# A change to a kernel

A Trainium2 kernel in Tile. Each change is traced through the code before it is run; then its result is given, and at the end why.

## The inputs

From the reference program:

~~~python
D_MODEL = 1024
BATCH = 1
SEQ = 512
DEPTH = 1
CHUNK = 64
Q_BLOCK = 128
CONV_DIM = D_MODEL // 2
CONV_WIDTH = 3
N_HEADS = 8
NOPE_DIM = 64
ROPE_DIM = 32
V_DIM = 64
Q_LORA = 384
KV_LORA = 256
ROPE_THETA = 10000.0
D_FF = 2816
PLE_DIM = 256
EPS = 1e-6
QK_DIM = NOPE_DIM + ROPE_DIM
SPLIT_SIZES = (CONV_DIM, CONV_DIM, CONV_DIM, Q_LORA, KV_LORA, ROPE_DIM, D_MODEL, D_MODEL)
N_IN = CONV_DIM * 3 + Q_LORA + KV_LORA + ROPE_DIM + 2 * D_MODEL
DEPTH_2 = 2
N_MIXERS = 3
EXPAND = 2
D_INNER = EXPAND * D_MODEL
GLA_HEADS = 4
GLA_DK = D_MODEL // GLA_HEADS
GLA_DV = D_INNER // GLA_HEADS
GLA_RANK = 16
GLA_GATE_NORM = 16.0
GLA_CHUNK = 64
DSA_HEADS = 16
DSA_HEAD_DIM = D_INNER // DSA_HEADS
IDX_HEADS = 8
IDX_DIM = 64
TOPK_MAX = 256
ATTN_SCALE = DSA_HEAD_DIM ** -0.5
INDEX_SCALE = (IDX_HEADS ** -0.5) * (IDX_DIM ** -0.5)
CONV_WIDTH_2 = 31
ROPE_THETA_2 = 500000.0
DSA_ROT_DIM = DSA_HEAD_DIM // 4
IDX_ROT_DIM = IDX_DIM // 4
ALPHA = (2 * DEPTH_2) ** 0.25
NORM_EPS = 1e-5
def setup_inputs(seed=0):
    out = dict(first_inputs(seed))
    for name, value in second_inputs(seed + 1).items():
        if name != "x":
            out[name + "_2"] = value
    return out
def setup_inputs(seed=0):
    import zlib
    import numpy as np
    out = dict(_drawn_inputs(seed))
    spreads = {}
    factors = {'g_q_lat': 8.0,
     'g_kv_lat': 7.359,
     'b_ffn_conv': 7.149,
     'gla_b_a_2': 7.194,
     'gla_gn_g_2': 8.0}
    for name, (base, spread) in spreads.items():
        noise = np.random.default_rng([zlib.crc32(name.encode()), seed]).standard_normal(out[name].shape)
        drawn = base * np.exp(spread * noise) if base else spread * noise
        out[name] = __import__('jax').numpy.asarray(drawn.astype(out[name].dtype))
    for name, factor in factors.items():
        out[name] = (out[name] * factor).astype(out[name].dtype)
    return out
~~~

## The kernel

This version passes the check below. Parts that the changes do not touch are left out, as marked.

~~~python
from contextlib import ExitStack, contextmanager
import numpy as np
import concourse.bass as bass
import concourse.tile as tile
from concourse import mybir
F32 = mybir.dt.float32
F32R = mybir.dt.float32r
I32 = mybir.dt.int32
BF16 = mybir.dt.bfloat16
U32 = mybir.dt.uint32
AF = mybir.ActivationFunctionType
OP = mybir.AluOpType
AX = mybir.AxisListType
S = 512
D = 1024
NB = 4
DC = D // 128
D_FF = 2816
FC = D_FF // 128
EPS = 1e-6
LN_EPS = 1e-5
ALPHA = 4.0 ** 0.25
QK_SCALE = 96.0 ** -0.5
ATTN_SCALE = 128.0 ** -0.5
INDEX_SCALE = (8 ** -0.5) * (64 ** -0.5)
TOPK = 128
NEG = -1.0e30
FILL = -3.0e38
FULL = slice(0, S)
HALVES = (slice(0, S // 2), slice(S // 2, S))
TAKEN = -3.3e38
AHEAD = 40
ORDER = mybir.DependencyInfo(mybir.DependencyClass.NoSync, mybir.DependencyReason.DATA)
ORDERED = "ordered"
WBUFS = 8
TMP = 6
VEC = {}
# ... lines 38 to 43 left out
NVEC = _n
CON = {}
# ... lines 46 to 50 left out
NCON = _n
# ... lines 52 to 66 left out
    i1 = np.concatenate([inv1, inv1])
# ... lines 68 to 81 left out
def program(tc, a, out, upto=99):
    nc = tc.nc
    top = ExitStack()
    wp = top.enter_context(tc.tile_pool(name="wp", bufs=4, reuse_waits="tile"))
    cp = top.enter_context(tc.tile_pool(name="cp", bufs=1, reuse_waits="tile"))
    sp = top.enter_context(tc.tile_pool(name="sp", bufs=2, reuse_waits="tile"))
    pp = top.enter_context(tc.tile_pool(name="pp", bufs=1, space=bass.MemoryType.PSUM))
    pe = nc.tensor
    class Engine:
        def __init__(self, eng):
            self.eng, self.last = eng, None
        def __getattr__(self, name):
            f = getattr(self.eng, name)
            def call(*args, **kw):
                r = f(*args, **kw).ins
                if ORDERED in self.state:
                    if self.last is not None:
                        tc.add_manual_dep(r, self.last.name, ORDER, reason="order of the program")
                    self.last = r
            return call
# ... lines 102 to 104 left out
    def ordered():
        act.last = dve.last = None
        Engine.state.add(ORDERED)
        yield
        Engine.state.clear()
    top.enter_context(tc.manual_schedule(engines={mybir.EngineType.PE}))
    BUFS = {"mm": 3, "s": 2, "t": 2, "o": 1}
    def bank(tag):
        return pp.tile([128, S], F32, name="ps_" + tag, tag=tag, bufs=BUFS[tag])
    def tmp(name, dt=F32):
        return sp.tile([128, S], dt, name=name, tag="tmp", bufs=TMP)
    def f32v(x):
        return x.bitcast(F32)
    def copy(o_, i_, scale=1.0):
        act.activation(o_, i_, AF.Copy, scale=scale)
    def sub(o_, x, y):
        dve.tensor_tensor(o_, x, y, op=OP.subtract)
    def mul(o_, x, y):
        dve.tensor_tensor(o_, x, y, op=OP.mult)
    def add(o_, x, y):
        dve.tensor_tensor(o_, x, y, op=OP.add)
    def split(hi, lo, src, g=None):
        if g is None:
            copy(hi, src)
            sub(lo, src, f32v(hi))
        else:
            copy(hi, src, scale=g)
            dve.scalar_tensor_tensor(lo, src, g, f32v(hi), op0=OP.mult, op1=OP.subtract)
    class Slab:
        def __init__(self, ap, cols):
            self.cols, self.parts = cols, []
            self.step = 512 if cols % 384 else 384
            self.raw = wp.tile([128, 1024], F32, name="raw", tag="raw", bufs=4)
            with tc.high_priority(offset=AHEAD):
                nc.sync.dma_start(self.raw[:, :cols], ap)
        def split(self, n=2):
            for c in range(len(self.parts) * self.step, self.cols, self.step)[:n]:
                n = min(self.step, self.cols - c)
                hi = wp.tile([128, 512], F32R, name="whi", tag="whi", bufs=WBUFS)
                lo = wp.tile([128, 512], F32R, name="wlo", tag="wlo", bufs=WBUFS)
                with tc.high_priority(offset=AHEAD):
                    copy(hi[:, :n], self.raw[:, c:c + n])
                    sub(lo[:, :n], self.raw[:, c:c + n], f32v(hi[:, :n]))
                self.parts.append((hi, lo))
            return self
        def __call__(self, c, m):
            i, o = c // self.step, c % self.step
            assert o + m <= self.step
            return tuple(t_[:, o:o + m] for t_ in self.parts[i])
    def slab(ap, cols):
        return Slab(ap, cols).split()
    def part(ps, w, off, xs, m=128, k0=0, k1=None, cs=FULL):
        n = len(xs)
        for k in range(k0, n if k1 is None else k1):
            hi, lo = w(off + m * k, m)
            rh, rl = (t_[:, cs] for t_ in xs[k])
            pe.matmul(ps[:m, cs], hi, rh, start=(k == 0), stop=False)
            pe.matmul(ps[:m, cs], hi, rl, start=False, stop=False)
            pe.matmul(ps[:m, cs], lo, rh, start=False, stop=(k == n - 1))
    def proj(w, off, xs, m=128, tag="mm", cs=FULL):
        ps = bank(tag)
        part(ps, w, off, xs, m, cs=cs)
        return ps[:, cs]
    def proj_abreast(tiles, xs, tags=("mm", "mm", "mm")):
        pss = [bank(tag) for tag, _ in zip(tags, tiles)]
        for k in range(len(xs)):
            for ps, (w, off, m) in zip(pss, tiles):
                part(ps, w, off, xs, m, k, k + 1)
        return pss
    def mm3(ps, terms):
        n = len(terms)
        for i, ((lh, ll), (rh, rl)) in enumerate(terms):
            pe.matmul(ps, lh, rh, start=(i == 0), stop=False)
            pe.matmul(ps, lh, rl, start=False, stop=False)
            pe.matmul(ps, ll, rh, start=False, stop=(i == n - 1))
    class Stream:
        def __init__(self, steps=()):
            self.steps = list(steps)
        def run(self, n=1):
            for _ in range(min(n, len(self.steps))):
                self.steps.pop(0)()
        def drain(self):
            self.run(len(self.steps))
    drp = top.enter_context(tc.tile_pool(name="drp", bufs=1, space=bass.MemoryType.DRAM))
    vec = cp.tile([128, NVEC], F32, name="vec")
    nc.scalar.dma_start(vec, a["vec"])
    con = cp.tile([128, CON["decay"]], F32, name="con")
    con2 = cp.tile([128, NCON - CON["inv"]], F32, name="con2")
# ... lines 193 to 195 left out
    ones = cp.tile([128, 1], F32, name="ones")
    dve.memset(ones, 1.0)
    def vcol(name, i):
        return vec[:, VEC[name] + i:VEC[name] + i + 1]
    def ccol(name, i):
        j = CON[name] - CON["inv"] + i
        return con2[:, j:j + 1]
    X = cp.tile([128, DC, S], F32, name="X")
    XH = cp.tile([128, DC, S], F32R, name="XH")
    XL = cp.tile([128, DC, S], F32R, name="XL")
    xs = [(XH[:, c, :], XL[:, c, :]) for c in range(DC)]
    class Acc:
        def __init__(self, name):
            self.t = sp.tile([128, S], F32, name="acc_" + name, tag="acc", bufs=2)
            self.begun = set()
        def begin(self, cs):
            new = not self.begun & {cs.start, "all"}
            self.begun.add("all" if cs == FULL else cs.start)
            return new
        def add(self, src, cs=FULL):
            if self.begin(cs):
                dve.tensor_copy(self.t[:, cs], src)
            else:
                add(self.t[:, cs], self.t[:, cs], src)
        def square(self, src, cs=FULL):
            if self.begin(cs):
                act.activation(self.t[:, cs], src, AF.Square)
                return lambda: None
            q = tmp("sq")[:, cs]
            act.activation(q, src, AF.Square)
            return lambda: add(self.t[:, cs], self.t[:, cs], q)
        def add_square(self, src, cs=FULL):
            self.square(src, cs)()
        def total(self, ps, c, blocks=range(NB)):
            for i, b in enumerate(blocks):
                pe.matmul(ps[:, c + i:c + i + 1], self.t[:, b * 128:(b + 1) * 128], ones, start=True, stop=True)
    def small(name, w=NB):
        return sp.tile([128, w], F32, name=name, tag=name, bufs=2)
    def rsqrt(v, name, w=NB):
        y = small(name, w)
        t = small(name + "_t", w)
        steps = [lambda: dve.tensor_scalar(y.bitcast(I32), v.bitcast(I32), 1, None, op0=OP.logical_shift_right),
                 lambda: dve.tensor_scalar(y.bitcast(I32), y.bitcast(I32), -1.0, float(0x5F3759DF), op0=OP.mult,
                                           op1=OP.add)]
        steps += [lambda: dve.scalar_tensor_tensor(t, y, -0.5, v, op0=OP.mult, op1=OP.mult),
                  lambda: mul(t, t, y),
                  lambda: dve.scalar_tensor_tensor(y, t, 1.5, y, op0=OP.add, op1=OP.mult)] * 3
        return y, steps
    def rms(acc, n, eps, name, blocks=range(NB), tag="t", steps=None):
        w = len(blocks)
        ps = bank(tag)
        acc.total(ps, 0, blocks)
        v = small(name + "_v", w)
        y, more = rsqrt(v, name, w)
        more = [lambda: dve.tensor_scalar(v, ps[:, 0:w], 1.0 / n, eps, op0=OP.mult, op1=OP.add)] + more
        if steps is None:
            run(more)
        else:
            steps += more
        return y
    def run(steps):
        for f in steps:
            f()
    def spread(*rs):
        ps = bank("t")
        cols = [r[:, b:b + 1] for r in rs for b in range(r.shape[1])]
        for b, r in enumerate(cols):
            pe.matmul(ps[:, b * 128:(b + 1) * 128], r.to_broadcast([128, 128]), ident, start=True, stop=True)
        return ps
    def seam(tail, stats, norm, fills, ws, xs_, ms=(128, 128, 128)):
        blocks = (range(0, NB // 2), range(NB // 2, NB))
        for t_ in tail:
            t_(HALVES[0])
        tail[0](HALVES[1])
        steps = []
        r = stats(blocks[0], steps)
        run(steps)
        for t_ in tail[1:]:
            t_(HALVES[1])
        for w in ws:
            w.split(1)
        ps_ = spread(*r)
        fills = list(fills)
        c0, kb = max(len(fills) - 2, 1), round(9.5 - 4 / 3 * len(fills))
        pss = [bank(tag) for tag in ("s", "s", "mm")]
        steps = []
        def some(n=1):
            run(steps[:n])
            del steps[:n]
        def chunks(cs, ps_, after):
            late = []
            for c in range(DC):
                now, then = norm(c, cs, ps_)
                for f in now:
                    f()
                    some()
                run(late)
                some()
                late = then
                after(c)
            run(late)
        def abreast(k0, k1, cs):
            for k in range(k0, k1):
                for p_, w, m in zip(pss, ws, ms):
                    part(p_, w, 0, xs_, m, k, k + 1, cs)
        def after_a(c):
            nonlocal r
            if fills:
                fills.pop(0)()
            if c == 1:
                r = stats(blocks[1], steps)
            if c0 <= c < c0 + len(ws):
                ws[c - c0].split(1)
        with ordered():
            chunks(HALVES[0], ps_, after_a)
            some(len(steps))
            abreast(0, kb, HALVES[0])
            ps_ = spread(*r)
            abreast(kb, DC, HALVES[0])
            chunks(HALVES[1], ps_, lambda c: None)
            abreast(0, DC, HALVES[1])
        return pss
    def pt_view(t_, t):
        v = t_[:, t * 128:(t + 1) * 128]
        return bass.AP(tensor=v.tensor, offset=v.offset, ap=[v.ap[0], [384, t + 1], [1, 128]])
    def pt_tiles(pool, bufs, w=1664):
        hi = pool.tile([128, w], F32R, name="pthi", tag="pthi", bufs=bufs)
        lo = pool.tile([128, w], F32R, name="ptlo", tag="ptlo", bufs=bufs)
        for t_ in (hi, lo):
            nc.gpsimd.memset(t_[:, 1408:1536].bitcast(F32), 0.0)
        return hi, lo
    def pt_terms(pt, j):
        c0 = min(j, 2) * 128
        return c0, tuple(t_[:, j * 384 + c0:j * 384 + S] for t_ in pt)
    def weighted(ps, m, vs, pt):
        for j in range(NB):
            c0, r = pt_terms(pt, j)
            vh, vl = vs[j]
            for i, (l_, r_) in enumerate(((vh, r[0]), (vh, r[1]), (vl, r[0]))):
                pe.matmul(ps[:m, c0:], l_, r_, start=(j == 0 and i == 0), stop=(j == NB - 1 and i == 2))
    def soft_exp(p_, src, scale, nb, sm):
        act.activation(p_, src, AF.Exp, bias=nb, scale=scale, accum_out=sm)
        dve.reciprocal(sm, sm)
        dve.tensor_scalar(p_, p_, sm, None, op0=OP.mult)
    def soft_t(p_, t, pt):
        n = (t + 1) * 128
        ps = bank("t")
        for j in range(t + 1):
            pe.transpose(ps[:, j * 128:(j + 1) * 128], p_[:, j * 128:(j + 1) * 128], ident)
        pv = ps[:, :n].rearrange("p (j c) -> p j c", c=128)
        hi, lo = pt_view(pt[0], t), pt_view(pt[1], t)
        copy(hi, pv)
        sub(lo, pv, f32v(hi))
    def angles(dst, pos, i):
        ang, n_ = tmp("ang"), tmp("turn")
        magic = 12582912.0
        dve.tensor_scalar(ang, pos, ccol("inv", i), None, op0=OP.mult)
        dve.tensor_scalar(n_, ang, float(np.float32(1 / (2 * np.pi))), ccol("off", i), op0=OP.mult, op1=OP.add)
        dve.tensor_scalar(n_, n_, magic, None, op0=OP.add)
        dve.tensor_scalar(n_, n_, magic, None, op0=OP.subtract)
        for c in COS_STEPS:
            dve.scalar_tensor_tensor(ang, n_, -c, ang, op0=OP.mult, op1=OP.add)
        dve.tensor_scalar(ang, ang, ccol("offpi", i), 3.1415925, op0=OP.add, op1=OP.min)
        dve.tensor_scalar(ang, ang, -3.1415925, None, op0=OP.max)
        act.activation(dst, ang, AF.Sin)
    class Emb:
        def __init__(self, name, pt_ap, w_ap):
            self.name, self.pt_ap, self.w_ap = name, pt_ap, w_ap
            self.E, self.away = None, {}
        def load(self, pool):
            self.w = {}
            self.x = []
            for k in range(2):
                pr = tmp("pr")
                nc.sync.dma_start(pr, self.pt_ap[:, k * S:(k + 1) * S])
                h_ = pool.tile([128, S], F32R, name=f"{self.name}h{k}", bufs=1)
                l_ = pool.tile([128, S], F32R, name=f"{self.name}l{k}", bufs=1)
                split(h_, l_, pr)
                self.x.append((h_, l_))
        def hold(self, pool):
            self.E = pool.tile([128, DC, S], F32, name="E" + self.name, bufs=1)
            for i, d in self.away.items():
                nc.sync.dma_start(self.E[:, i, :], d)
        def steps(self, *tiles):
            ws = {j: slab(self.w_ap[j // 2][:, j % 2 * 512:j % 2 * 512 + 512], 512)
                  for j in sorted({i // 2 for i in tiles})}
            return [lambda i=i: self.tile(i, ws[i // 2]) for i in tiles]
        def step(self, *tiles):
            run(self.steps(*tiles))
        def tile(self, i, w):
            ps = proj(w, (i % 2) * 256, self.x)
            if self.E is None:
                t_ = tmp("eaway")
                copy(t_, ps)
                self.away[i] = drp.tile([128, S], F32, name=f"{self.name}d{i}", bufs=1)
                nc.sync.dma_start(self.away[i], t_)
            else:
                copy(self.E[:, i, :], ps)
    def pool(stack, name, side=None, bufs=1):
        return stack.enter_context(tc.tile_pool(name=name, bufs=bufs, reuse_waits="tile", side=side))
    emb1 = Emb("e1", a["pT"], a["w_ple_proj"])
    emb2 = Emb("e2", a["p2T"][0], a["ple_w"][0])
    LAST, LAST_OUT = 3, 6
    FILLS = (0, 1, 2, 3, 4, 5), (), (3, 4, 5, 6), (2, 3, 4), (5, 6, 7)
# ... lines 400 to 406 left out
    for c0, c1 in ((0, 1), (1, 2), (2, 4), (4, 6), (6, 8)):
        with tc.high_priority(offset=AHEAD):
# ... lines 409 to 413 left out
    acc = Acc("x")
    for c in range(DC):
        acc.add_square(X[:, c, :])
    QNH = ap_.tile([128, 3, S], F32R, name="QNH")
    QNL = ap_.tile([128, 3, S], F32R, name="QNL")
    KVH = ap_.tile([128, 2, S], F32R, name="KVH")
    KVL = ap_.tile([128, 2, S], F32R, name="KVL")
    accq, acck = Acc("q"), Acc("kv")
    for i, ps in enumerate(proj_abreast([(lambda c, m, i=i: w_first[c // 128](128 * i, m), 0, 128)
                                         for i in range(3)], xs)):
# ... lines 424 to 426 left out
        ps = proj(slab(w_in[i], 1024), 0, xs, tag="s")
# ... lines 428 to 431 left out
    CV = [X[:, 4 + c, :] for c in range(4)]
    r_u2 = small("ru2")
    mul(r_u2, r_u, r_u)
    def latent(acc_, n, name):
        ps_ = bank("t")
        acc_.total(ps_, 0)
        v = small(name + "_v")
        dve.scalar_tensor_tensor(v, ps_[:, 0:NB], 1.0 / n, r_u2, op0=OP.mult, op1=OP.mult)
        dve.tensor_scalar(v, v, EPS, None, op0=OP.add)
        r, steps = rsqrt(v, name)
        run(steps)
        o_ = small(name + "_r")
        mul(o_, r, r_u)
        return o_
    kr = proj(slab(w_in[2], 1024), 0, xs)
    copy(rub, spread(r_u))
    rub2 = ap_.tile([128, S], F32, name="rub2")
# ... lines 449 to 464 left out
    KT, QT = ([tuple(ap_.tile([128, S], F32R, name=f"{n}{p}{par}") for p in "hl") for par in range(2)]
# ... lines 466 to 479 left out
    mkq = ap_.tile([1, 128], BF16, name="mkq")
    mkk = ap_.tile([1, 128], BF16, name="mkk")
# ... lines 482 to 487 left out
        def c_half(k0, k1):
            if k0 == 0:
                st["ps"] = bank("mm")
                st["w"] = slab(w_in[3 + 3 * c], 1024)
            part(st["ps"], st["w"], 0, xs, 128, k0, k1)
            if k1 == DC:
                st["ac"] = tmp("ac")
                copy(st["ac"], st["ps"])
# ... lines 496 to 510 left out
        def b_half(k0, k1):
            if k0 == 0:
                st["ps"] = bank("mm")
                st["w"] = slab(w_in[5 + 3 * c], 1024)
            part(st["ps"], st["w"], 0, xs, 128, k0, k1)
            if k1 == DC:
                mul(CV[c], st["ps"], CV[c])
# ... lines 518 to 523 left out
    VH = ap_.tile([128, NB, 512], F32R, name="VH")
    VL = ap_.tile([128, NB, 512], F32R, name="VL")
    wv = slab(a["w_kv_v"], 1024)
    for b in range(NB):
        ps = bank("s" if b % 2 else "mm")
# ... lines 529 to 532 left out
    OBH = m1.tile([128, 4, S], F32R, name="OBH")
    OBL = m1.tile([128, 4, S], F32R, name="OBL")
    WQ, PR, MX = {}, {}, {}
    def mla_k(p):
        ps_ = proj(slab(a["w_kv_k"][:, p * 256:(p + 1) * 256], 256), 0, kvn)
        kf = tmp("kf")
        mul(kf, ps_, rkb)
        for par in range(2):
            r = slice(64 * par, 64 * par + 64)
            split(KT[par][0][r, :], KT[par][1][r, :], kf[r, :])
    def mla_q(h):
        if h % 2 == 0:
            WQ[0] = slab(a["w_q_up"][h // 2], 768)
        ps_ = proj(WQ[0], (h % 2) * 384, qn)
        qf = tmp("qf")
        mul(qf, ps_, TO if h % 2 else TE)
        split(QT[h % 2][0], QT[h % 2][1], qf)
    def mla_s(h, t):
# ... lines 551 to 556 left out
        ps_ = bank("s")
# ... lines 558 to 564 left out
        p_ = PR[h, t] = ap_.tile([128, n], F32, name=f"p{t}", tag=f"p{t}")
        soft_exp(p_, ps_[:, :n], srq[:, t:t + 1], nb, sm)
    def mla_av(h, pt):
        ps_ = bank("o")
        par, p = h % 2, h // 2
        m = 64 * (par + 1)
        weighted(ps_, m, [(VH[:, j, p * 128:p * 128 + m], VL[:, j, p * 128:p * 128 + m]) for j in range(NB)], pt)
        o = slice(64 * par, 64 * par + 64)
        split(OBH[o, p, :], OBL[o, p, :], ps_[o, :])
# ... lines 574 to 604 left out
    CH = mx_.tile([128, 4, S], F32R, name="CH")
    CL = mx_.tile([128, 4, S], F32R, name="CL")
    M1 = my_.tile([128, DC, S], F32, name="M1")
    MH = mx_.tile([128, DC, S], F32R, name="MH")
    ML = mx_.tile([128, DC, S], F32R, name="ML")
# ... lines 610 to 615 left out
    for half, (name, src) in enumerate((("w_a_out", ca), ("w_b_out", ob))):
        for i in range(DC):
# ... lines 618 to 621 left out
            if i % 2 == 0:
                wo = slab(a[name][i // 2], 1024)
            ps = proj(wo, (i % 2) * 512, src)
            if half == 0:
                mul(M1[:, i, :], ps, g)
            else:
                mul(g, ps, g)
                add(g, g, M1[:, i, :])
                split(MH[:, i, :], ML[:, i, :], g)
    ms = [(MH[:, c, :], ML[:, c, :]) for c in range(DC)]
    for c in range(DC):
        nc.sync.dma_start(X[:, c, :], xin[:, c * S:(c + 1) * S])
    def post_norm(tail, y, acc_, gname, pre, fills, ws, xs_, ms=(128, 128, 128)):
        nacc = Acc("n") if pre else None
        sums = []
        def norm(c, cs, ps_):
            t_ = tmp("pn")[:, cs]
            x_, h_, l_ = (b_[:, c, cs] for b_ in (X, XH, XL))
            g_ = vcol(pre, c) if pre else None
            def first():
                dve.scalar_tensor_tensor(t_, y[:, c, cs], vcol(gname, c), ps_[:, HALVES[0]], op0=OP.mult, op1=OP.mult)
            def second():
                add(x_, x_, t_)
                copy(h_, x_, 1.0 if g_ is None else g_)
                if pre:
                    sums.append(nacc.square(x_, cs))
            def last():
                if g_ is None:
                    sub(l_, x_, f32v(h_))
                else:
                    dve.scalar_tensor_tensor(l_, x_, g_, f32v(h_), op0=OP.mult, op1=OP.subtract)
                if pre:
                    sums.pop(0)()
            return (first, second), (last,)
        pss = seam(tail, lambda bs, steps: [rms(acc_, D, EPS, "rp", bs, "o", steps)], norm, fills, ws, xs_, ms)
        return pss, nacc
    def rows(w_ap, i0, i1, xs_, pss=(), tags=()):
        for i, ps_ in enumerate(pss):
            yield i, ps_
        for n, i in enumerate(range(i0 + len(pss), i1)):
            yield i, proj(slab(w_ap[i], 1024), 0, xs_, tag=tags[n] if n < len(tags) else "mm")
    def tail_of(w_ap, tiles, xs_, drain, cols=1024):
        ws = [slab(w_ap[i], cols) for i in tiles]
        return [lambda cs, i=i, w=w: drain(i, proj(w, 0, xs_, cs=cs), cs) for i, w in zip(tiles, ws)]
    def first_of(w_ap):
        return [Slab(w_ap[i], 1024) for i in range(3)]
    Y = M1
    acc = Acc("y")
    def drain_o(i, ps, cs=FULL):
        acc.add_square(ps, cs)
        copy(Y[:, i, cs], ps)
    pss = proj_abreast([(slab(a["w_o"][i], 1024), 0, 128) for i in range(3)], ms)
    for i, ps in rows(a["w_o"], 0, DC - LAST, ms, pss, ("s", "s")):
        drain_o(i, ps)
    tail = tail_of(a["w_o"], range(DC - LAST, DC), ms, drain_o)
    mxs.close()
    emb1.hold(pool(phe, "ple", "right"))
    pss, acc = post_norm(tail, Y, acc, "g_mix_post", "g_ffn_pre", emb1.steps(*FILLS[0]),
                         first_of(a["w_ffn_up"]), xs)
    ph.close()
    def finish():
        for c in range(DC):
            nc.sync.dma_start(out[:, c * S:(c + 1) * S], X[:, c, :])
        top.close()
# ... lines 686 to 690 left out
    Y = fp.tile([128, DC, S], F32, name="Y")
    RU = fp.tile([128, S], F32, name="RU")
    def conv_f(i, ps_):
        s_ = fp.tile([128, S], F32, name="up", tag="up", bufs=2)
        mul(s_, ps_, RU)
        t_ = tmp("upt")
        act.activation(t_, s_, AF.Identity, bias=vcol("b_ffn", i), scale=vcol("conv_ffn", 88 + i))
        dve.scalar_tensor_tensor(t_[:, 1:], s_[:, :S - 1], vcol("conv_ffn", 44 + i), t_[:, 1:],
                                 op0=OP.mult, op1=OP.add)
        dve.scalar_tensor_tensor(t_[:, 2:], s_[:, :S - 2], vcol("conv_ffn", i), t_[:, 2:],
                                 op0=OP.mult, op1=OP.add)
        return t_
    fs, gts = {}, {}
    ups = rows(a["w_ffn_up"], 0, 2 * FC, xs, pss, ("mm", "mm", "o"))
    first = [next(ups) for _ in range(4)]
    r = rms(acc, D, EPS, "rf")
    first.append(next(ups))
    copy(RU, spread(r))
    first.append(next(ups))
    def f_tile(k):
        if k >= FC:
            return
        for j in range(2):
            i, ps_ = first.pop(0) if first else next(ups)
            t_ = conv_f(i, ps_)
            if j == 0:
                gt = t_
                act.activation(gt, gt, AF.Gelu_apprx_tanh)
        mul(t_, t_, gt)
        fs[k] = tuple(fp.tile([128, S], F32R, name="f" + n_, tag="f" + n_, bufs=9) for n_ in "hl")
        split(fs[k][0], fs[k][1], t_)
    groups = ((0, 8), (8, 15), (15, 22))
    nacc = Acc("f")
    f_tile(0)
    for gi, (k0, k1) in enumerate(groups):
# ... lines 726 to 729 left out
        n = (k1 - k0) * 128
        last = gi == len(groups) - 1
        def drain_f(i, ps, cs=FULL):
            if gi == 0:
                copy(Y[:, i, cs], ps)
            else:
                add(Y[:, i, cs], ps, Y[:, i, cs])
                if last:
                    nacc.add_square(Y[:, i, cs], cs)
        pss = proj_abreast([(slab(wd[i], n), 0, 128) for i in range(3)], fx)
        for i in range(DC - LAST if last else DC):
            drain_f(i, pss[i] if i < 3 else proj(slab(wd[i], n), 0, fx, tag="s" if i < 5 else "mm"))
    tail = tail_of(wd, range(DC - LAST, DC), fx, drain_f, n)
    pe2 = ExitStack()
    emb2.load(pool(pe2, "ple2x", "right"))
    pss, _ = post_norm(tail, Y, nacc, "g_ffn_post", None, emb1.steps(6, 7) + emb2.steps(0, 1, 2),
                       first_of(a["w_ple_gate"]), xs)
    ph.close()
    if upto < 3:
        phe.close()
        return finish()
    E_ = emb1.E
    nacc = Acc("e")
    def drain_e(i, ps, cs=FULL):
        g = tmp("pg")[:, cs]
        act.activation(g, ps, AF.Sigmoid)
        mul(E_[:, i, cs], E_[:, i, cs], g)
        nacc.add_square(E_[:, i, cs], cs)
    for i, ps in rows(a["w_ple_gate"], 0, DC - LAST, xs, pss):
        drain_e(i, ps)
    pss, _ = post_norm(tail_of(a["w_ple_gate"], range(DC - LAST, DC), xs, drain_e), E_, nacc, "g_ple_post", None,
                       emb2.steps(*FILLS[2]),
                       [Slab(a["gla_a"], 768)] + [Slab(a["gla_qk"][j], 1024) for j in range(2)],
                       xs, (96, 128, 128))
    pe2.close()
    phe.close()
    if upto < 4:
        return finish()
    def ln_ple(layer, tail, s1, s2, emb, last, fills):
        E_ = emb.E
        def stats(bs, steps):
            ps_ = bank("o")
            s1.total(ps_, 0, bs)
            s2.total(ps_, 2, bs)
            mv = small("ln_mv")
            mu, v = mv[:, 0:2], mv[:, 2:4]
            m2, v2, nm = (small("ln_" + n_, 2) for n_ in ("m2", "v", "nm"))
            r, more = rsqrt(v2, "ln_r", 2)
            steps += [lambda: dve.tensor_scalar(mv, ps_[:, 0:4], 1.0 / D, None, op0=OP.mult),
                      lambda: mul(m2, mu, mu),
                      lambda: sub(v, v, m2),
                      lambda: dve.tensor_scalar(v2, v, 0.0, LN_EPS, op0=OP.max, op1=OP.add)]
            steps += more
            steps.append(lambda: dve.scalar_tensor_tensor(nm, mu, -1.0, r, op0=OP.mult, op1=OP.mult))
            return r, nm
        def norm(c, cs, ps_):
            x_, h_, l_ = (b_[:, c, cs] for b_ in (X, XH, XL))
            t_ = tmp("pn")[:, cs]
            g_, b_ = vcol("ln_g", 8 * layer + c), vcol("ln_b", 8 * layer + c)
            def second():
                add(t_, ps_[:, HALVES[1]], t_)
                act.activation(h_, t_, AF.Identity, bias=b_, scale=g_)
                act.activation(x_, t_, AF.Identity, bias=b_, scale=g_)
            return (lambda: mul(t_, ps_[:, HALVES[0]], x_), second), (lambda: sub(l_, x_, f32v(h_)),)
        w_ap = a["ple_gate_w"][layer]
        pss = seam(tail, stats, norm, fills, first_of(w_ap), xs)
        for i, ps_ in rows(w_ap, 0, DC, xs, pss):
            g_ = tmp("pg")
            act.activation(g_, ps_, AF.Sigmoid)
            mul(g_, g_, E_[:, i, :])
            add(X[:, i, :], X[:, i, :], g_)
            if last:
                nc.sync.dma_start(out[:, i * S:(i + 1) * S], X[:, i, :])
        if not last:
            for i in range(DC):
                split(XH[:, i, :], XL[:, i, :], X[:, i, :])
    WO = {}
    def w_out(name, grp, i, ts, sums=None, cs=FULL):
        if i % 2 == 0 and cs.start == 0:
            WO[name, i] = slab(a[name][4 * grp + i // 2], 1024)
        ps_ = proj(WO[name, i - i % 2], (i % 2) * 512, ts, cs=cs)
        x_ = X[:, i, cs]
        if grp == 0:
            dve.scalar_tensor_tensor(x_, x_, ALPHA, ps_, op0=OP.mult, op1=OP.add)
        else:
            add(x_, ps_, x_)
        if sums:
            sums[0].add(x_, cs)
            sums[1].add_square(x_, cs)
    def w_out_tail(name, ts, sums):
        for i in range(DC - LAST_OUT):
            w_out(name, 3, i, ts, sums)
        return [lambda cs, i=i: w_out(name, 3, i, ts, sums, cs) for i in range(DC - LAST_OUT, DC)]
    ph = ExitStack()
    gp = pool(ph, "gla")
    gqs = ExitStack()
    gq = pool(gqs, "glaq")
    dech = gq.tile([128, 384], F32R, name="dech")
    dec = tmp("dec")[:, 0:384]
    nc.sync.dma_start(dec, a["con"][:, CON["decay"]:CON["decay"] + 384])
    copy(dech, dec)
    W2 = gq.tile([128, 1024], F32R, name="W2")
    for c in range(0, 1024, S):
        w2r = tmp("w2r")
        nc.sync.dma_start(w2r[0:96, :], a["gla_w2"][:, c:c + S])
        copy(W2[0:96, c:c + S], w2r[0:96, :])
        sub(W2[32:64, c:c + S], w2r[32:64, :], f32v(W2[32:64, c:c + S]))
    AS = gq.tile([128, S], F32R, name="AS")
    upper = gq.tile([128, 128], U32, name="upper")
    jp = gq.tile([128, 128], F32, name="jp")
# ... lines 840 to 842 left out
    for i in range(2):
        t_ = gq.tile([128, 128], F32, name=f"diag{i}")
        nc.gpsimd.memset(t_, 0.0)
        dg.append(t_)
    GH, GL, EX, VS, ZS, PTS, TS, QKS, GACC, VW = ({} for _ in range(10))
    def gla_decay(h, b):
        if b == 0:
            GH[h] = gq.tile([128, NB, 256], F32R, name="GH", tag="GH")
            GL[h] = gq.tile([128, NB, 256], F32R, name="GL", tag="GL")
        ps_ = bank("s")
        pe.matmul(ps_[:, :256], AS[0:96, b * 128:(b + 1) * 128], W2[0:96, h * 256:(h + 1) * 256],
                  start=True, stop=True)
        e_ = tmp("ge")[:, 0:256]
        act.activation(e_, ps_[:, :256], AF.Abs)
        act.activation(e_, e_, AF.Exp, scale=-1.0)
        act.activation(e_, e_, AF.Ln, bias=1.0)
        dve.scalar_tensor_tensor(e_, ps_[:, :256], 0.0, e_, op0=OP.min, op1=OP.subtract)
        split(GH[h][:, b, :], GL[h][:, b, :], e_)
    def gla_qk_keep(h, j, ps_):
        QKS[h, j] = gq.tile([128, S], F32, name="gqk", tag="gqk", bufs=4)
        copy(QKS[h, j], ps_, scale=1.0 / 16 if j < 2 else 1.0)
    def gla_qk(h, j):
        gla_qk_keep(h, j, proj(slab(a["gla_qk"][4 * h + j], 1024), 0, xs))
    def gla_exp(h, c, b):
        if (c, b) == (0, 0):
            EX[h] = []
        if b == 0:
            EX[h].append((gq.tile([128, 4, S], F32, name="ex", tag="ex", bufs=2),
                          gq.tile([128, 3, 128], F32, name="far", tag="far", bufs=2)))
        ex, far = EX[h][c]
        ps_ = bank("s")
        for i, g_ in enumerate((GH[h], GL[h])):
            pe.matmul(ps_[:, :384], g_[:, b, c * 128:(c + 1) * 128], dech, start=(i == 0), stop=(i == 1))
        bl = slice(b * 128, (b + 1) * 128)
        act.activation(ex[:, 0:3, bl], ps_[:, :384].rearrange("p (a b) -> p a b", a=3), AF.Exp)
        act.activation(ex[:, 3, bl], ps_[:, 0:128], AF.Exp, scale=-1.0)
        if b < NB - 1:
            return
        q_, k_ = QKS[h, c], QKS[h, 2 + c]
        tot = gq.tile([128, 2], F32, name="tot", tag="tot", bufs=2)
        for i in range(2):
            dve.tensor_copy(tot[:, i:i + 1], ex[:, 2, (i + 1) * 128 + 127:(i + 1) * 128 + 128])
        mul(ex[:, 0, :], ex[:, 0, :], k_)
        mul(ex[:, 1, :], ex[:, 1, :], k_)
        mul(ex[:, 2, :], ex[:, 2, :], q_)
        mul(ex[:, 3, :], ex[:, 3, :], q_)
        q2, q3 = ex[:, 2, 256:384], ex[:, 2, 384:512]
        dve.tensor_scalar(far[:, 0, :], q2, tot[:, 0:1], None, op0=OP.mult)
        dve.tensor_scalar(far[:, 2, :], q3, tot[:, 1:2], None, op0=OP.mult)
        dve.tensor_scalar(far[:, 1, :], far[:, 2, :], tot[:, 0:1], None, op0=OP.mult)
    def gla_v(h, b):
        if b == 0:
            VS[h] = tuple(gp.tile([128, NB, S], F32R, name="gv" + n_, tag="gv" + n_) for n_ in "hl")
            VW[0] = [slab(a["gla_v"][4 * h + k], 1024) for k in range(4)]
        vh, vl = VS[h]
        ps_ = bank("mm")
        bl = slice(b * 128, (b + 1) * 128)
        mm3(ps_, [((xs[k][0][:, bl], xs[k][1][:, bl]),
                   VW[0][k // 2](k % 2 * 512, 512)) for k in range(DC)])
        split(vh[:, b, :], vl[:, b, :], ps_)
    def gla_z(h, i):
        if i == 0:
            ZS[h] = gp.tile([128, 4, S], F32, name="gz", tag="gz")
        ps_ = proj(slab(a["gla_z"][4 * h + i], 1024), 0, xs)
        act.activation(ZS[h][:, i, :], ps_, AF.Silu)
# ... lines 908 to 911 left out
        ps_ = bank("t")
# ... lines 913 to 930 left out
    def gla_av(h, vc):
        vh, vl = VS[h]
        ps_ = bank("o" if vc % 2 else "s")
        vb = slice(vc * 128, (vc + 1) * 128)
        weighted(ps_, 128, [(vh[:, j, vb], vl[:, j, vb]) for j in range(NB)], PTS[h])
        if vc == 0:
            GACC[h] = Acc("o")
        GACC[h].add_square(ps_)
        dve.scalar_tensor_tensor(ZS[h][:, vc, :], ps_, vcol("gn_g", 4 * h + vc), ZS[h][:, vc, :],
                                 op0=OP.mult, op1=OP.mult)
    def gla_norm(h, rb):
        th, tl = (t_[:, :].rearrange("p (a b) -> p a b", a=4) for t_ in PTS[h])
        os_ = ZS[h]
        for vc in range(4):
            mul(os_[:, vc, :], rb, os_[:, vc, :])
            split(th[:, vc, :], tl[:, vc, :], os_[:, vc, :])
        TS[h] = [(th[:, c, :], tl[:, c, :]) for c in range(4)]
    act.activation(AS[0:96, :], pss[0][0:96, :], AF.Identity, bias=ccol("a_one", 0)[0:96, :], scale=1.0)
    sub(AS[64:96, :], pss[0][64:96, :], f32v(AS[64:96, :]))
    gla_qk_keep(0, 0, pss[1])
    gla_qk_keep(0, 1, pss[2])
    gla_qk(0, 2)
    gla_decay(0, 0)
    gla_decay(0, 1)
    gla_qk(0, 3)
    gla_decay(0, 2)
    gla_decay(0, 3)
    back = Stream(lambda c=c, b=b: gla_exp(0, c, b) for c in range(2) for b in range(NB))
    for b in range(NB):
        gla_v(0, b)
# ... lines 961 to 1030 left out
    IC = ip.tile([128, S], F32, name="IC")
    IS = ip.tile([128, S], F32, name="IS")
    RC = dp.tile([128, S], F32, name="RC")
    RS = dp.tile([32, S], F32, name="RS")
# ... lines 1035 to 1044 left out
    def rope_idx(ps_):
        t_, u_ = tmp("ixr"), tmp("ixu")
        dve.stream_shuffle(u_, ps_, ixm)
        mul(t_, ps_, IC)
        mul(u_, u_, IS)
        add(t_, t_, u_)
        return t_
    def rope_head(ps_, hi, lo):
        t_, u_ = tmp("hr"), tmp("hu")[0:32, :]
        dve.stream_shuffle(u_, ps_[0:32, :], swm)
        mul(t_, ps_, RC)
        mul(u_, u_, RS)
        add(t_[0:32, :], t_[0:32, :], u_)
        split(hi, lo, t_)
    KIH = ip.tile([128, S], F32R, name="KIH")
    KIL = ip.tile([128, S], F32R, name="KIL")
    VH = dp.tile([128, NB, 128], F32R, name="dvh")
    VL = dp.tile([128, NB, 128], F32R, name="dvl")
    WI = ip.tile([128, NB, 8], F32, name="WI")
    KH = dp.tile([128, S], F32R, name="dkh")
    KL = dp.tile([128, S], F32R, name="dkl")
    SC = [dp.tile([128, 128 * (t + 1)], F32, name=f"SC{t}") for t in range(NB)]
    QS, ZD, QR = {}, {}, {}
    def dsa_z(h):
        ps_ = proj(slab(dw[7 + 2 * h], 1024), 0, xs)
        ZD[h] = zp.tile([128, S], F32, name=f"dz{h}")
        act.activation(ZD[h], ps_, AF.Silu)
    def dsa_q(h):
        qh = zp.tile([128, S], F32R, name="dqh", tag="dqh", bufs=2)
        ql = zp.tile([128, S], F32R, name="dql", tag="dql", bufs=2)
        rope_head(proj(slab(dw[6 + 2 * h], 1024), 0, xs), qh, ql)
        QS[h] = (qh, ql)
    pss = proj_abreast([(slab(dw[i], 1024), 0, 128) for i in range(3)], xs)
    split(KIH, KIL, rope_idx(pss[0]))
    QR[0] = pss[1], pss[2]
    wv = ip.tile([128, 1088], F32, name="wvi")
    nc.sync.dma_start(wv, a["dsa_vw"])
    wv = wv[:, :].rearrange("p (k c) -> p k c", k=DC)
    def dsa_v(b):
        ps_ = bank("sots"[b])
        for k in range(DC):
            pe.matmul(ps_[:, :136], X[:, k, b * 128:(b + 1) * 128], wv[:, k, :], start=(k == 0), stop=(k == DC - 1))
        split(VH[:, b, :], VL[:, b, :], ps_[:, 0:128])
        dve.tensor_scalar(WI[:, b, :], ps_[:, 128:136], INDEX_SCALE, None, op0=OP.mult)
    def idx_stack(h, r_):
        st = ip.tile([128, S], F32R, name="qst", tag="qst", bufs=2)
        a0, b0 = 64 * (h % 2), 64 - 64 * (h % 2)
        copy(st[a0:a0 + 64, :], r_[a0:a0 + 64, :])
        sub(st[b0:b0 + 64, :], r_[a0:a0 + 64, :], f32v(st[a0:a0 + 64, :]))
        return st
# ... lines 1095 to 1124 left out
    MK = SC
# ... lines 1126 to 1129 left out
    for t in range(1, NB):
# ... lines 1131 to 1134 left out
        wk[t] = ip.tile([128, n], F32, name=f"wk{t}")
    def topk_round(t):
        m8 = ip.tile([128, 8], F32, name="m8", tag="m8", bufs=4)
        dve.max(m8, cur[t])
        dve.match_replace(wk[t], m8, cur[t], TAKEN)
        cur[t] = wk[t]
    ROUNDS = TOPK // 8
# ... lines 1142 to 1160 left out
    HG = 4
    def dsa_s(h, t):
# ... lines 1163 to 1168 left out
        ps_ = bank("s")
        mm3(ps_[:, :n], [((qh[:, bl], ql[:, bl]), (KH[:, :n], KL[:, :n]))])
        n = (t + 1) * 128
        p_ = PR[h, t] = tp.tile([128, n], F32, name=f"dp{t}", tag=f"dp{t}")
# ... lines 1173 to 1175 left out
    def dsa_av(h, pt):
        ps_ = bank("o")
        weighted(ps_, 128, [(VH[:, j, :], VL[:, j, :]) for j in range(NB)], pt)
        mul(ZD[h], ps_, ZD[h])
    PR, MX = {}, {}
# ... lines 1181 to 1184 left out
    ts = None
    fill = Stream()
    rest = Stream(lambda h=h: dsa_z(h) for h in range(13, 16))
    for h in range(16):
# ... lines 1189 to 1207 left out
        if h % HG == HG - 1:
            fill.drain()
            ts = []
            for j in range(h - HG + 1, h + 1):
                th = tp.tile([128, S], F32R, name="dth", tag="dth", bufs=HG)
                tl = tp.tile([128, S], F32R, name="dtl", tag="dtl", bufs=HG)
# ... lines 1214 to 1223 left out
    tail = w_out_tail("dsa_w_out", ts, sums)
# ... lines 1225 to 1232 left out
COS_STEPS = (_C1, _C2, _C3, _C4)
def _tiles(w, m=128):
    k, n = w.shape
    return np.ascontiguousarray(
        w.reshape(k // 128, 128, n // m, m).transpose(2, 1, 0, 3).reshape(n // m, 128, k // 128 * m))
def _pairs(w, n):
    t = _tiles(w)
    return np.ascontiguousarray(t.reshape(t.shape[0] // n, n, 128, -1).transpose(0, 2, 1, 3).reshape(
        t.shape[0] // n, 128, -1))
def _moving(w, k=2, m=512):
    n = w.shape[0] // 128
    return np.ascontiguousarray(
        w.reshape(n // k, k, 128, w.shape[1] // m, m).transpose(3, 0, 2, 1, 4).reshape(-1, 128, k * m))
def _cols(v):
    return np.asarray(v).reshape(-1, 128).T
# ... lines 1248 to 1280 left out
    o["w_ffn_up"] = _tiles(i["w_ffn_up"][0][:, fo])
    o["w_ffn_down"] = _tiles(i["w_ffn_down"][0])
    o["w_ple_proj"] = _pairs(i["w_ple_proj"][0], 4)
    o["w_ple_gate"] = _tiles(i["w_ple_gate"][0])
# ... lines 1285 to 1287 left out
    o["gla_qk"] = _tiles(g[:, qk])
# ... lines 1289 to 1293 left out
    o["gla_a"] = _tiles(ga, 96)[0]
# ... lines 1295 to 1322 left out
def kernel(**inputs):
# ... lines 1324 to 1327 left out
    aps = {k[3:]: nc.dram_tensor(k, v.shape, mybir.dt.from_np(v.dtype), kind="ExternalInput").ap()
           for k, v in arrays.items()}
    o = nc.dram_tensor("out_0", (128, DC * S), F32, kind="ExternalOutput").ap()
# ... lines 1331 to 1336 left out
~~~

## The check

Each version is built for the chip and then run in the instruction-level simulator with its race detector on. The run must end, and the outputs must be finite and agree with the reference within bounds. A version can fail by a data race, a semaphore race, a deadlock, NaN or inf, wrong values, a read of memory that it has not written, or a refusal by the build. The simulator fills memory that was never written with NaN and refuses most reads of bytes that still belong to an earlier tile. Tile gives a tile its slot at its first write; tiles of one tag take their slots in the order in which the code first writes them, while other ready work may be reordered; a deadlock over slots is found when the kernel is built. The race detector takes semaphore waits and drains, with what follows from them, as order. Queue order serves between TensorE's matmuls and transposes, except in the row-tile case below; on another engine it does not order a compute instruction's write after an earlier compute instruction's read, whatever the distance. It also counts as data races, when nothing orders them, two engines on one PSUM bank and 32-partition quadrant, reads included; two matmuls from different row tiles of one tiling mode into one bank and quadrant; and two Pool instructions in which different Q7 cores both read or both write the same 16 partitions, the cores being counted from each operand's start partition. A wait on an engine's compute instruction covers its earlier compute instructions. Most reads of SBUF or PSUM bytes last written under another tensor's name are refused, padding included.

## Change 1, to the kernel above

~~~diff
--- before.py
+++ after.py
@@ -138,15 +138,18 @@
             with tc.high_priority(offset=AHEAD):
                 nc.sync.dma_start(self.raw[:, :cols], ap)
         def split(self, n=2):
-            for c in range(len(self.parts) * self.step, self.cols, self.step)[:n]:
-                n = min(self.step, self.cols - c)
-                hi = wp.tile([128, 512], F32R, name="whi", tag="whi", bufs=WBUFS)
-                lo = wp.tile([128, 512], F32R, name="wlo", tag="wlo", bufs=WBUFS)
+            for _ in range(min(n, -(-self.cols // self.step) - len(self.parts))):
                 with tc.high_priority(offset=AHEAD):
-                    copy(hi[:, :n], self.raw[:, c:c + n])
-                    sub(lo[:, :n], self.raw[:, c:c + n], f32v(hi[:, :n]))
-                self.parts.append((hi, lo))
+                    self.part()()
             return self
+        def part(self):
+            c = len(self.parts) * self.step
+            n = min(self.step, self.cols - c)
+            hi = wp.tile([128, 512], F32R, name="whi", tag="whi", bufs=WBUFS)
+            lo = wp.tile([128, 512], F32R, name="wlo", tag="wlo", bufs=WBUFS)
+            self.parts.append((hi, lo))
+            copy(hi[:, :n], self.raw[:, c:c + n])
+            return lambda: sub(lo[:, :n], self.raw[:, c:c + n], f32v(hi[:, :n]))
         def __call__(self, c, m):
             i, o = c // self.step, c % self.step
             assert o + m <= self.step
@@ -262,7 +265,7 @@
         for b, r in enumerate(cols):
             pe.matmul(ps[:, b * 128:(b + 1) * 128], r.to_broadcast([128, 128]), ident, start=True, stop=True)
         return ps
-    def seam(tail, stats, norm, fills, ws, xs_, ms=(128, 128, 128)):
+    def seam(tail, stats, norm, fills, ws, nxt, xs_, ms=(128, 128, 128)):
         blocks = (range(0, NB // 2), range(NB // 2, NB))
         for t_ in tail:
             t_(HALVES[0])
@@ -272,11 +275,13 @@
         run(steps)
         for t_ in tail[1:]:
             t_(HALVES[1])
-        for w in ws:
-            w.split(1)
+        for n in range(2):
+            for w in ws[:3 - n]:
+                w.split(1)
+        late_parts = {3: ws[2], 6: nxt, 7: nxt}
         ps_ = spread(*r)
         fills = list(fills)
-        c0, kb = max(len(fills) - 2, 1), round(9.5 - 4 / 3 * len(fills))
+        kb = round(9.5 - 4 / 3 * len(fills))
         pss = [bank(tag) for tag in ("s", "s", "mm")]
         steps = []
         def some(n=1):
@@ -291,8 +296,7 @@
                     some()
                 run(late)
                 some()
-                late = then
-                after(c)
+                late = then + after(c)
             run(late)
         def abreast(k0, k1, cs):
             for k in range(k0, k1):
@@ -304,15 +308,14 @@
                 fills.pop(0)()
             if c == 1:
                 r = stats(blocks[1], steps)
-            if c0 <= c < c0 + len(ws):
-                ws[c - c0].split(1)
+            return (late_parts[c].part(),) if c in late_parts else ()
         with ordered():
             chunks(HALVES[0], ps_, after_a)
             some(len(steps))
             abreast(0, kb, HALVES[0])
             ps_ = spread(*r)
             abreast(kb, DC, HALVES[0])
-            chunks(HALVES[1], ps_, lambda c: None)
+            chunks(HALVES[1], ps_, lambda c: ())
             abreast(0, DC, HALVES[1])
         return pss
     def pt_view(t_, t):
@@ -631,7 +634,7 @@
     ms = [(MH[:, c, :], ML[:, c, :]) for c in range(DC)]
     for c in range(DC):
         nc.sync.dma_start(X[:, c, :], xin[:, c * S:(c + 1) * S])
-    def post_norm(tail, y, acc_, gname, pre, fills, ws, xs_, ms=(128, 128, 128)):
+    def post_norm(tail, y, acc_, gname, pre, fills, ws, nxt, xs_, ms=(128, 128, 128)):
         nacc = Acc("n") if pre else None
         sums = []
         def norm(c, cs, ps_):
@@ -653,18 +656,19 @@
                 if pre:
                     sums.pop(0)()
             return (first, second), (last,)
-        pss = seam(tail, lambda bs, steps: [rms(acc_, D, EPS, "rp", bs, "o", steps)], norm, fills, ws, xs_, ms)
+        pss = seam(tail, lambda bs, steps: [rms(acc_, D, EPS, "rp", bs, "o", steps)], norm, fills, ws, nxt, xs_, ms)
         return pss, nacc
-    def rows(w_ap, i0, i1, xs_, pss=(), tags=()):
+    def rows(w_ap, i0, i1, xs_, pss=(), tags=(), pre=None):
         for i, ps_ in enumerate(pss):
             yield i, ps_
         for n, i in enumerate(range(i0 + len(pss), i1)):
-            yield i, proj(slab(w_ap[i], 1024), 0, xs_, tag=tags[n] if n < len(tags) else "mm")
+            yield i, proj(pre if pre and n == 0 else slab(w_ap[i], 1024), 0, xs_, tag=tags[n] if n < len(tags) else "mm")
     def tail_of(w_ap, tiles, xs_, drain, cols=1024):
         ws = [slab(w_ap[i], cols) for i in tiles]
         return [lambda cs, i=i, w=w: drain(i, proj(w, 0, xs_, cs=cs), cs) for i, w in zip(tiles, ws)]
     def first_of(w_ap):
-        return [Slab(w_ap[i], 1024) for i in range(3)]
+        ws = [Slab(w_ap[i], 1024) for i in range(4)]
+        return ws[:3], ws[3]
     Y = M1
     acc = Acc("y")
     def drain_o(i, ps, cs=FULL):
@@ -676,8 +680,8 @@
     tail = tail_of(a["w_o"], range(DC - LAST, DC), ms, drain_o)
     mxs.close()
     emb1.hold(pool(phe, "ple", "right"))
-    pss, acc = post_norm(tail, Y, acc, "g_mix_post", "g_ffn_pre", emb1.steps(*FILLS[0]),
-                         first_of(a["w_ffn_up"]), xs)
+    ws, nxt = first_of(a["w_ffn_up"])
+    pss, acc = post_norm(tail, Y, acc, "g_mix_post", "g_ffn_pre", emb1.steps(*FILLS[0]), ws, nxt, xs)
     ph.close()
     def finish():
         for c in range(DC):
@@ -701,7 +705,7 @@
                                  op0=OP.mult, op1=OP.add)
         return t_
     fs, gts = {}, {}
-    ups = rows(a["w_ffn_up"], 0, 2 * FC, xs, pss, ("mm", "mm", "o"))
+    ups = rows(a["w_ffn_up"], 0, 2 * FC, xs, pss, ("mm", "mm", "o"), nxt)
     first = [next(ups) for _ in range(4)]
     r = rms(acc, D, EPS, "rf")
     first.append(next(ups))
@@ -742,8 +746,8 @@
     tail = tail_of(wd, range(DC - LAST, DC), fx, drain_f, n)
     pe2 = ExitStack()
     emb2.load(pool(pe2, "ple2x", "right"))
-    pss, _ = post_norm(tail, Y, nacc, "g_ffn_post", None, emb1.steps(6, 7) + emb2.steps(0, 1, 2),
-                       first_of(a["w_ple_gate"]), xs)
+    ws, nxt = first_of(a["w_ple_gate"])
+    pss, _ = post_norm(tail, Y, nacc, "g_ffn_post", None, emb1.steps(6, 7) + emb2.steps(0, 1, 2), ws, nxt, xs)
     ph.close()
     if upto < 3:
         phe.close()
@@ -755,12 +759,13 @@
         act.activation(g, ps, AF.Sigmoid)
         mul(E_[:, i, cs], E_[:, i, cs], g)
         nacc.add_square(E_[:, i, cs], cs)
-    for i, ps in rows(a["w_ple_gate"], 0, DC - LAST, xs, pss):
+    for i, ps in rows(a["w_ple_gate"], 0, DC - LAST, xs, pss, (), nxt):
         drain_e(i, ps)
+    qk_next = Slab(a["gla_qk"][2], 1024)
     pss, _ = post_norm(tail_of(a["w_ple_gate"], range(DC - LAST, DC), xs, drain_e), E_, nacc, "g_ple_post", None,
                        emb2.steps(*FILLS[2]),
                        [Slab(a["gla_a"], 768)] + [Slab(a["gla_qk"][j], 1024) for j in range(2)],
-                       xs, (96, 128, 128))
+                       qk_next, xs, (96, 128, 128))
     pe2.close()
     phe.close()
     if upto < 4:
@@ -792,8 +797,9 @@
                 act.activation(x_, t_, AF.Identity, bias=b_, scale=g_)
             return (lambda: mul(t_, ps_[:, HALVES[0]], x_), second), (lambda: sub(l_, x_, f32v(h_)),)
         w_ap = a["ple_gate_w"][layer]
-        pss = seam(tail, stats, norm, fills, first_of(w_ap), xs)
-        for i, ps_ in rows(w_ap, 0, DC, xs, pss):
+        ws, nxt = first_of(w_ap)
+        pss = seam(tail, stats, norm, fills, ws, nxt, xs)
+        for i, ps_ in rows(w_ap, 0, DC, xs, pss, (), nxt):
             g_ = tmp("pg")
             act.activation(g_, ps_, AF.Sigmoid)
             mul(g_, g_, E_[:, i, :])
@@ -861,8 +867,8 @@
     def gla_qk_keep(h, j, ps_):
         QKS[h, j] = gq.tile([128, S], F32, name="gqk", tag="gqk", bufs=4)
         copy(QKS[h, j], ps_, scale=1.0 / 16 if j < 2 else 1.0)
-    def gla_qk(h, j):
-        gla_qk_keep(h, j, proj(slab(a["gla_qk"][4 * h + j], 1024), 0, xs))
+    def gla_qk(h, j, w=None):
+        gla_qk_keep(h, j, proj(w or slab(a["gla_qk"][4 * h + j], 1024), 0, xs))
     def gla_exp(h, c, b):
         if (c, b) == (0, 0):
             EX[h] = []
@@ -949,7 +955,7 @@
     sub(AS[64:96, :], pss[0][64:96, :], f32v(AS[64:96, :]))
     gla_qk_keep(0, 0, pss[1])
     gla_qk_keep(0, 1, pss[2])
-    gla_qk(0, 2)
+    gla_qk(0, 2, qk_next)
     gla_decay(0, 0)
     gla_decay(0, 1)
     gla_qk(0, 3)
~~~

### Trace

**Step 1. Inventory, in the diff's order.**
- `Slab.split` / `Slab.part`: one part per call. It touches tags `whi` and `wlo` (8 slots each), copies on `act`, and hands `sub` back as a lambda.
- `seam` gains `nxt`. Five parts are split up front (`ws[:3]`, then `ws[:2]`), with `late_parts = {3: ws[2], 6: nxt, 7: nxt}`. The `c0` expression goes.
- `chunks`: `late = then + after(c)`. `after_a` returns a tuple, and the second half gets `lambda c: ()`.
- `post_norm` passes `nxt` on. `rows` takes `pre` for its first fresh projection.
- `first_of`: four `Slab` objects instead of three, tag `raw` (4 slots).
- Mix and FFN callers: `ws, nxt = first_of(...)` becomes a statement ahead of the `post_norm` call.
- GLA caller: `qk_next = Slab(...)` ahead of `tail_of`; `gla_qk` takes `w`.
- `ln_ple`: the unpacked `first_of`, then `seam` with `nxt`.

**Step 2. Python of `part` and the tuples.**
Inside the class, `self.part` is the method; the free function `part` is still the name used in `proj` and `abreast`. `split(1)` on an unsplit 1024-column slab gives `min(1, 2 - 0) = 1`; `split()` gives 2; a 512-column slab gives 1. `part` computes `c = 0`, then 512, and appends after that. The lambda closes over its own `hi`, `lo`, `c` and `n`. `then` is a tuple in both `norm` functions, `(last,)` and `(lambda: sub(...),)`, so `then + after(c)` joins tuples. `w or slab(...)` is sound, as `Slab` defines no length. These close.

**Step 3. Are all parts made before use?**
For `ws[0]` and `ws[1]`, both parts are made up front. `ws[2]` gets part 0 up front and part 1 at c=3. `nxt` gets parts at c=6 and c=7. `abreast` reads `ws` after the first `chunks`, and `rows` reads `nxt` after `seam`. `gla_a` with 768 columns has step 384, so two parts. For c=7 the lambda is in `late` and is run by the trailing `run(late)`. Closed: each `lo` has a writer before its reader.

**Step 4. `whi` slots inside the seam.**
Three fill slabs of 512 columns hold 3 slots, and five up-front parts make 8. The ninth, at c=3, takes the slot of the first fill slab, whose tiles ran by c=1. The tenth and eleventh, at c=6 and c=7, need the second and third fill slabs to be done. With `FILLS[0]` six steps are popped at c=0..5, so both are done. With five fills or four they end sooner. The count fits, and the ordered `copy` waits on earlier PE work.

**Step 5. `raw` slots at the mix seam. Can the fill slabs get a slot?**
Order of the code now:
1. `tail_of(a["w_o"], ...)` makes 3 slabs, each fully split; their raws are freed by their own copies and subs.
2. `ws, nxt = first_of(a["w_ffn_up"])` makes four raws R0..R3, each first written by `nc.sync.dma_start(self.raw[:, :cols], ap)`. Nothing splits them yet.
3. `emb1.steps(*FILLS[0])` is evaluated as an argument: `j` in {0, 1, 2}, so three `slab(..., 512)`, each with a raw E0..E2 and an immediate split into whi e0..e2.
4. Inside `seam`, `w.split(1)` is the first read of R0.

Tag `raw` has `bufs=4`. R0..R3 fill all four slots, so E0's DMA needs one of them back. R0 is the earliest to be freed, and only after both its parts are read: `self.raw[:, c:c + n]` at c=0 and c=512. Before the change, `emb1.steps` stood in the argument list ahead of `first_of`, and only three unsplit raws followed it.

**Step 6. Could the scheduler run R0's splits first?**
R0's copy needs a fresh `whi` tile, w0. In the code, e0, e1 and e2 are written ahead of w0 under tag `whi`, and tiles of one tag are first written in code order. So w0's first write follows e0's. e0's copy reads E0, whose DMA waits for a raw slot, which waits for R0's release, which waits for R0's copies, w0 among them. That is a cycle:
E0 DMA → release of a raw among R0..R3 → copy into a `whi` after e0 → copy into e0 → E0 DMA.
R1, R2 and R3 close it alike, as all their parts also come after e0. Priority `AHEAD` changes only the choice among ready instructions, and none of these is ready. The omitted lines 400 to 406 and 409 to 413 lie before this point and can free none of R0..R3.

**Step 7. The FFN seam.**
`ws, nxt = first_of(a["w_ple_gate"])` again precedes `emb1.steps(6, 7) + emb2.steps(0, 1, 2)`, which make 1 + 2 slabs. The cycle is the same. `emb2.load` uses `tmp`, not `raw`, and plays no part.

**Step 8. The GLA seam.**
`qk_next` holds one raw through `tail_of` and the fills. Those slabs split at once, so three slots serve them in turn. The three further `Slab` objects then bring the total to four unsplit raws, with no new raw before their splits. This place does not stall.

**Step 9. `ln_ple`.**
`first_of` holds four raws before `seam` runs its tail. The tails from `w_out_tail` call `w_out(..., cs)` for i = 2..7 at `HALVES[0]`, and for i = 2, `i % 2 == 0 and cs.start == 0` makes `slab(a[name][...], 1024)`. Its raw is the fifth, and its `whi` comes ahead of every part of `ws`. With three slabs one raw slot was left over for these; now there is none. This is a second, independent form of the same cycle, at least for the call given the printed `w_out_tail("dsa_w_out", ...)` if passed on in the left-out lines.

**Step 10. Other places.**
The `act` and `dve` operands are unchanged in kind (SBUF F32 to F32R), and the PSUM banks are unchanged. `rows(..., ("mm", "mm", "o"), nxt)` uses `nxt` once, at `n == 0`. Nothing here is met before slot allocation.

**Step 11. Weighing.**
The first fault is the raw-slot cycle at the mix seam. It does not depend on timing, because four unsplit raws own all four slots while the fifth is needed ahead of any of their splits. The FFN seam repeats it, and `ln_ple` has its own form. The forecast is a deadlock over slots, found while the kernel is built, before any simulated value exists.

Verdict before the run: it deadlocks (chance of passing: 3 in 100).

### Result

The version deadlocked.

~~~text
DeadlockException: Deadlock detected!
Tile raw_3175 (needed by I-3176, InstDMACopy from kernel.py::139) is waiting for a slot of tag 'raw' (without tag= or offset=, a tile's tag is its name) of pool 'wp' (bufs=4); all of that tag's slots are held by raw_3167, raw_3169, raw_3171, raw_3173.
If the tiles on a line above must be live at the same time, raise bufs= for their tag or give some of them another tag.
  line 1337, in kernel: with tile.TileContext(nc) as tc:
~~~

## Trying a fix

Steps 5 and 6 found it: raw_3167 to raw_3173 are R0..R3 of w_ffn_up, and raw_3175, wanted by I-3176, is E0 in a tag with bufs=4. Making the fourth slab after the up-front splits mends this seam and those of steps 7 and 9.

~~~diff
--- before.py
+++ after.py
@@ -279,5 +279,6 @@
             for w in ws[:3 - n]:
                 w.split(1)
-        late_parts = {3: ws[2], 6: nxt, 7: nxt}
+        nxt[0] = Slab(nxt[0], 1024)
+        late_parts = {3: ws[2], 6: nxt[0], 7: nxt[0]}
         ps_ = spread(*r)
         fills = list(fills)
@@ -663,11 +664,10 @@
             yield i, ps_
         for n, i in enumerate(range(i0 + len(pss), i1)):
-            yield i, proj(pre if pre and n == 0 else slab(w_ap[i], 1024), 0, xs_, tag=tags[n] if n < len(tags) else "mm")
+            yield i, proj(pre[0] if pre and n == 0 else slab(w_ap[i], 1024), 0, xs_, tag=tags[n] if n < len(tags) else "mm")
     def tail_of(w_ap, tiles, xs_, drain, cols=1024):
         ws = [slab(w_ap[i], cols) for i in tiles]
         return [lambda cs, i=i, w=w: drain(i, proj(w, 0, xs_, cs=cs), cs) for i, w in zip(tiles, ws)]
     def first_of(w_ap):
-        ws = [Slab(w_ap[i], 1024) for i in range(4)]
-        return ws[:3], ws[3]
+        return [Slab(w_ap[i], 1024) for i in range(3)], [w_ap[3]]
     Y = M1
     acc = Acc("y")
@@ -762,5 +762,5 @@
     for i, ps in rows(a["w_ple_gate"], 0, DC - LAST, xs, pss, (), nxt):
         drain_e(i, ps)
-    qk_next = Slab(a["gla_qk"][2], 1024)
+    qk_next = [a["gla_qk"][2]]
     pss, _ = post_norm(tail_of(a["w_ple_gate"], range(DC - LAST, DC), xs, drain_e), E_, nacc, "g_ple_post", None,
                        emb2.steps(*FILLS[2]),
@@ -956,5 +956,5 @@
     gla_qk_keep(0, 0, pss[1])
     gla_qk_keep(0, 1, pss[2])
-    gla_qk(0, 2, qk_next)
+    gla_qk(0, 2, qk_next[0])
     gla_decay(0, 0)
     gla_decay(0, 1)
~~~

Three unsplit raws leave one slot through which fill and tail slabs pass, since each splits at once. When seam makes the fourth slab, ws[0] and ws[1] are fully split, so only ws[2] still needs its raw. No space is added. The whi count stays at eight, with three later parts taking slots of finished fills. The remaining risk is a second fault in the interleaved parts or in left-out callers, hidden by the first; a pass is likely. Chance of passing: 86 in 100.

The patched version passed the check.

The pass confirms that the message's cycle is gone and that no second fault stood behind it in the simulator; the patched version was not run on a chip. The message names no seam, so R0..R3 of `w_ffn_up` and E0 are a likely reading. The patch cures the fault and keeps the interleaved parts. It gives up the fourth slab's earlier DMA. No hunk was tested alone, the FFN, GLA and `ln_ple` ones included.

## Why change 1 failed

The deciding rule comes from the stated check: a tile gets its slot at its first write, and one tag's first writes follow code order. Here tags `raw` and `whi` wait on each other through it. Before the change two things protected these lines: the fills stood first in the argument list, and only three slabs stood unsplit, so one `raw` slot stayed free for the slabs made after them.

On a chip. The build stops while the instructions are being ordered, so no program exists and nothing reaches a chip.

The trace in hindsight. Steps 5 and 6 decided it, and both hold.

The result settles that the build sees a cycle over `raw`, not which seam it is. The FFN form of step 7 and the `ln_ple` form of step 9 were never run separately, and step 9 leaned on left-out calls and said so. The patched version has neither form, since `seam` makes the fourth slab after both parts of `ws[0]` and `ws[1]` are split. Step 8's claim that the GLA seam does not stall was not run in its old order; there too the patched version makes the slab of `qk_next` later. The pass shows that the `whi` slots counted in step 4 suffice, as the build finds no deadlock over them.

To carry over. When a change adds a prefetched tile or moves its creation ahead of other users of the tag, count the tiles of that tag that are written but not yet consumable. Where they fill all of its slots, check that no later tile of the tag must be written before their first release.
